# Two transformer blocks with convolution, two attentions and a gated feed-forward

A Trainium2 kernel in Tile, and a series of changes to it. Each change is traced through the code, then its result is given.

The kernel runs two transformer blocks over 1024 tokens of width 1024. Operands are split into high and low F32R parts (`hi` on ScalarE, `lo` mostly on VectorE), and TensorE adds up their products in PSUM banks of tag `ps`. Python generators such as `attn1_stream` and `conv_stream` are interleaved by `weave`, and weights pass through the first-in first-out queues of `WQ` (`specs`, `raw`, `ready`). Large SBUF tiles share the 46 slots of tag `t4`, smaller ones the tags `t2` and `sm`, and results needed later go to DRAM tiles such as `gb_d` and are loaded back. Tile derives the semaphores from the order of the reads and writes in the code, and each tag's slots are taken in that order.

## The inputs

The reference program's inputs, by name, type and shape:

~~~text
x: float32 [1, 1024, 1024]
norm_g: float32 [1, 1024]
w_in: float32 [1, 1024, 8704]
conv_w: float32 [1, 3, 1024]
q_norm_g: float32 [1, 64]
k_norm_g: float32 [1, 64]
sinks: float32 [1, 16]
w_conv_out: float32 [1, 1024, 1024]
w_attn_out: float32 [1, 1024, 1024]
gate_b: float32 [1, 2048]
w_out: float32 [1, 1024, 1024]
p_2: float32 [1, 1, 1024, 256]
attn_w_in_2: float32 [1, 1024, 3088]
attn_b_f_2: float32 [1, 16]
attn_w_out_2: float32 [1, 1024, 1024]
ssm_w_in_2: float32 [0, 1024, 6176]
ssm_conv_w_2: float32 [0, 4, 4096]
ssm_conv_b_2: float32 [0, 4096]
ssm_dt_bias_2: float32 [0, 32]
ssm_A_log_2: float32 [0, 32]
ssm_D_2: float32 [0, 32]
ssm_norm_w_2: float32 [0, 2048]
ssm_w_out_2: float32 [0, 2048, 1024]
ln_mix_g_2: float32 [1, 1024]
ln_mix_b_2: float32 [1, 1024]
ffn_w_up_2: float32 [1, 1024, 5632]
ffn_conv_w_2: float32 [1, 3, 2816]
ffn_conv_b_2: float32 [1, 2816]
ffn_w_down_2: float32 [1, 2816, 1024]
ln_ffn_g_2: float32 [1, 1024]
ln_ffn_b_2: float32 [1, 1024]
ple_w_proj_2: float32 [1, 256, 1024]
ple_w_gate_2: float32 [1, 1024, 1024]
ple_b_gate_2: float32 [1, 1024]
~~~

## The kernel

This version passes the check below. Parts that the changes do not touch are left out, as marked.

~~~python
import math
from collections import deque
from contextlib import ExitStack
from itertools import chain
import concourse.bass as bass
import concourse.tile as tile
from concourse import mybir
from concourse._compat import with_exitstack
TC = dict(schedule_with_timeline_sim=True)
HP = 400
LAG = 3
NP = 6
RATIO = 2.1
NCONV, NG, NTR = 3, 1, 5
N4, N2 = 46, 8
NPLAIN = 3
F32 = mybir.dt.float32
F32R = mybir.dt.float32r
AF = mybir.ActivationFunctionType
OP = mybir.AluOpType
PSUM = bass.MemoryType.PSUM
S = 1024
D = 1024
NT = S // 128
KT = D // 128
ALPHA = 2.0 ** 0.25
FFN = 2816
BIG = 1e30
C_V, C_B, C_C, C_Z, C_Q, C_K, C_VV, C_ZA, C_G = 0, 1024, 2048, 3072, 4096, 5120, 5376, 5632, 6656
def drain(gen):
    for _ in gen:
        pass
def weave(a, b, ratio):
    ta = tb = 0.0
    while True:
        if b is None or ta <= tb * ratio:
            try:
                ta += next(a)
            except StopIteration:
                return
        else:
            try:
                tb += next(b)
            except StopIteration:
                b = None
@with_exitstack
def tile_two_blocks(ctx: ExitStack, tc: tile.TileContext, I, out, dbg=None):
    nc = tc.nc
    pe, act, dve, pool, sp = nc.tensor, nc.scalar, nc.vector, nc.gpsimd, nc.sync
    con = ctx.enter_context(tc.tile_pool(name="con", bufs=1))
    small = ctx.enter_context(tc.tile_pool(name="small", bufs=24))
    p4 = ctx.enter_context(tc.tile_pool(name="p4", bufs=N4))
    psp = ctx.enter_context(tc.tile_pool(name="psp", bufs=8, space=PSUM))
    dr = ctx.enter_context(tc.tile_pool(name="dr", bufs=1, space=bass.MemoryType.DRAM))
    def t4(shape=(128, 1024), dt=F32, name="t4"):
        return p4.tile(list(shape), dt, name=name, tag="t4")
    def sm(n=1, name="sm"):
        return small.tile([128, 16], F32, name=name, tag="sm")[:, :n]
    def bank(name="ps"):
        return psp.tile([128, 512], F32, name=name, tag="ps")
    def f(ap):
        return ap.bitcast(F32)
    def hi(dst, src, scale=None, bias=None):
        if bias is not None or (scale is not None and not isinstance(scale, float)):
            act.activation(dst, src, AF.Identity, bias=0.0 if bias is None else bias,
                           scale=1.0 if scale is None else scale)
        else:
            act.activation(dst, src, AF.Copy, scale=1.0 if scale is None else scale)
    def lo(dst, src, h, scale=None, eng=None):
        if scale is None:
            (eng or dve).tensor_tensor(out=dst, in0=src, in1=f(h), op=OP.subtract)
        else:
            dve.scalar_tensor_tensor(out=dst, in0=src, scalar=scale, in1=f(h), op0=OP.mult, op1=OP.subtract)
    class XT:
        def __init__(self, name):
            self.name = name
            self.t = {}
        def pair(self, half, kp):
            if (half, kp) not in self.t:
                self.t[half, kp] = (t4((128, 2, 512), F32R, self.name + "h"),
                                    t4((128, 2, 512), F32R, self.name + "l"))
            return self.t[half, kp]
        def mov(self, kt, half):
            h, l = self.pair(half, kt // 2)
            return h[:, kt % 2, :], l[:, kt % 2, :]
        def sta(self, kt, t):
            h, l = self.pair(t // 4, kt // 2)
            s = slice((t % 4) * 128, (t % 4) * 128 + 128)
            return h[:, kt % 2, s], l[:, kt % 2, s]
        def tok(self, kp, t):
            h, l = self.pair(t // 4, kp)
            s = slice((t % 4) * 128, (t % 4) * 128 + 128)
            return h[:, :, s], l[:, :, s]
    class WQ:
        def __init__(self, depth):
            self.specs = deque()
            self.raw = deque()
            self.ready = deque()
            self.depth = depth
            self.eng = None
        def add(self, fn):
            self.specs.append(fn)
        def fetch(self, n):
            while len(self.raw) < n and self.specs:
                self.raw.append(self.specs.popleft()())
        def split(self):
            r = self.raw.popleft()
            shape = list(r.shape)
            h = t4(shape, F32R, "wh")
            l = t4(shape, F32R, "wl")
            hi(h, r)
            lo(l, r, h, eng=self.eng)
            self.ready.append((h, l))
        def get(self, ahead=1):
            self.fetch(1)
            if not self.ready:
                self.split()
            w = self.ready.popleft()
            self.fetch(self.depth)
            while len(self.ready) < ahead and self.raw:
                self.split()
                self.fetch(self.depth)
            return w
    def spec_unit(src, c0):
        def go():
            r = t4((128, KT, 128), F32, "wraw")
            sp.dma_start(out=r, in_=src[:, c0:c0 + 128].rearrange("(k p) c -> p k c", p=128))
            return r
        return go
    def spec_rows(src, k0, nk, c0, n, extra=()):
        def go():
            tot = n + sum(b for _, b in extra)
            r = t4((128, nk, tot), F32, "wraw")
            o = 0
            for a, b in ((c0, n),) + tuple(extra):
                sp.dma_start(out=r[:, :, o:o + b],
                             in_=src[k0 * 128:(k0 + nk) * 128, a:a + b].rearrange("(k p) c -> p k c", p=128))
                o += b
            return r
        return go
    MM = 216.0
    def gemm_ws(w, x, half, step=2):
        ps = bank()
        for kt in range(KT):
            xh, xl = x.mov(kt, half)
            pe.matmul(ps, lhsT=w[0][:, kt, :], rhs=xh, start=kt == 0, stop=False)
            pe.matmul(ps, lhsT=w[0][:, kt, :], rhs=xl, start=False, stop=False)
            pe.matmul(ps, lhsT=w[1][:, kt, :], rhs=xh, start=False, stop=kt == KT - 1)
            if kt % step == step - 1:
                yield 3 * step * MM
        return ps
    def gemm_xs(x, t, wk, n, ps=None, step=2, kts=range(KT)):
        if ps is None:
            ps = bank()
        c = max(107.0, n / 2.4)
        for kt in kts:
# ... lines 157 to 160 left out
            pe.matmul(ps[:, :n], lhsT=xl, rhs=wh, start=False, stop=kt == kts[-1])
            if kt % step == step - 1:
                yield 3 * step * c
        return ps
    ones = con.tile([128, 128], F32, name="ones")
    dve.memset(ones, 1.0)
    ident = con.tile([128, 128], F32, name="ident")
    pool.affine_select(out=ident, in_=ones, pattern=[[1, 128]], compare_op=OP.is_equal, fill=0.0,
                       base=0, channel_multiplier=-1)
    pm0 = t4((128, 128), name="pm0")
    dve.memset(pm0, 0.0)
    pm1 = t4((128, 128), name="pm1")
    dve.memset(pm1, 0.0)
    pm2 = t4((128, 128), name="pm2")
    dve.memset(pm2, 0.0)
    xt = []
    x_rows = I["x"][0]
    for t in range(4):
        r = t4(name="x")
        sp.dma_start(out=r, in_=x_rows[t * 128:(t + 1) * 128, :])
        xt.append(r)
        if t == 1:
            sp.dma_start(out=pm0[0:8, :], in_=I["norm_g"].rearrange("a (r c) -> (a r) c", c=128))
    w_in = I["w_in"][0]
    wq = WQ(2)
    for ct in range(NCONV):
        for c in (C_V, C_C, C_B, C_Z):
            wq.add(spec_unit(w_in, c + ct * 128))
    for c in range(NG + NTR):
        wq.add(spec_unit(w_in, C_G + D + c * 128))
    w2i = I["attn_w_in_2"][0]
    def add_v(g):
        if g == 0:
            for k0, nk in ((0, 3), (3, 3), (6, 2)):
                wq.add(spec_rows(w2i, k0, nk, 2048, 256, ((3072, 16),)))
        else:
            for k0 in (0, 4):
                wq.add(spec_rows(w2i, k0, 4, 2048 + g * 256, 256))
    wup, wdn = I["ffn_w_up_2"][0], I["ffn_w_down_2"][0]
    def add_later():
        for u in ("w_conv_out", "w_attn_out"):
            for c in range(8):
                wq.add(spec_unit(I[u][0], c * 128))
        for ch in range(2):
            for kp in range(4):
                wq.add(spec_rows(I["w_out"][0], 2 * kp, 2, ch * 512, 512))
        add_v(0)
        for j in range(8):
            wq.add(spec_unit(w2i, j * 128))
            wq.add(spec_unit(w2i, 1024 + j * 128))
            if j % 2 == 1 and j < 7:
                add_v(j // 2 + 1)
        for ch in range(2):
            for kp in range(4):
                wq.add(spec_rows(I["attn_w_out_2"][0], 2 * kp, 2, ch * 512, 512))
        for ct in range(NPLAIN):
            wq.add(spec_unit(wup, FFN + ct * 128))
            wq.add(spec_unit(wup, ct * 128))
    wq.fetch(2)
    for t in range(4, 8):
        r = t4(name="x")
        sp.dma_start(out=r, in_=x_rows[t * 128:(t + 1) * 128, :])
        xt.append(r)
    wq.fetch(2)
    sp.dma_start(out=pm1[8:32, :], in_=I["conv_w"].rearrange("a k (r c) -> (a k r) c", c=128))
    sp.dma_start(out=pm1[32:48, :], in_=I["gate_b"].rearrange("a (r c) -> (a r) c", c=128))
    for i, n in enumerate(("q_norm_g", "k_norm_g")):
        for h2 in range(2):
            sp.dma_start(out=pm1[48 + i:49 + i, h2 * 64:h2 * 64 + 64], in_=I[n])
    sp.dma_start(out=pm2[0:66, :], in_=I["ffn_conv_w_2"].rearrange("a k (r c) -> (a k r) c", c=128))
    sp.dma_start(out=pm2[66:88, :], in_=I["ffn_conv_b_2"].rearrange("a (r c) -> (a r) c", c=128))
    nsink = con.tile([128, 16], F32, name="nsink")
    sp.dma_start(out=nsink, in_=I["sinks"].to_broadcast([128, 16]))
    bf = con.tile([128, 16], F32, name="bf")
    sp.dma_start(out=bf, in_=I["attn_b_f_2"].to_broadcast([128, 16]))
    identr = con.tile([128, 128], F32R, name="identr")
    dve.tensor_copy(identr, ident)
    nhalf = con.tile([128, 16], F32, name="nhalf")
    pool.memset(nhalf, -0.5)
    zer = t4((128, 128), name="zer")
    pool.memset(zer, 0.0)
    maskp = con.tile([128, 256], F32, name="maskp")
    pool.affine_select(out=maskp[:, 0:128], in_=zer, pattern=[[1, 128]], compare_op=OP.is_gt, fill=BIG,
                       base=0, channel_multiplier=-1)
    pool.affine_select(out=maskp[:, 128:256], in_=zer, pattern=[[-1, 128]], compare_op=OP.is_ge, fill=BIG,
                       base=0, channel_multiplier=1)
    maskr = con.tile([128, 128], F32R, name="maskr")
    dve.tensor_copy(maskr, maskp[:, 128:256])
    dve.tensor_scalar(nsink, nsink, -1.0, None, op0=OP.mult)
    pv0 = con.tile([128, 8], F32, name="pv0")
    pv1 = con.tile([128, 128], F32, name="pv1")
    pv2 = con.tile([128, 128], F32, name="pv2")
    gq8 = con.tile([128, 1], F32, name="gq8")
    def params():
        for src, dst in ((pm1, pv1), (pm2, pv2)):
            ps = bank()
            pe.transpose(ps[:, :128], src, ident)
            dve.tensor_copy(dst, ps[:, :128])
        dve.tensor_scalar(gq8, pv1[:, 48:49], -0.125, None, op0=OP.mult)
    def params0():
        ps = bank()
        pe.transpose(ps[:, :128], pm0, ident)
        dve.tensor_copy(pv0, ps[:, :8])
    gk = pv1[:, 49:50]
    def rstd_of(ss, n, scale, eps):
        v = sm(n)
        pool.tensor_scalar(v, ss, scale, eps, op0=OP.mult, op1=OP.add)
        r = sm(n)
        pool.tensor_tensor(out=r, in0=v, in1=nhalf[:, :n], op=OP.pow)
        return r
# ... lines 271 to 273 left out
    def norm(t):
        ss = sm()
        h = t4(name="h")
        if t in range(8):
            act.activation(h, xt[t], AF.Square, accum_out=ss)
        else:
            dve.tensor_tensor_reduce(out=h, in0=xt[t], in1=xt[t], scale=1.0, scalar=0.0, op0=OP.mult, op1=OP.add,
                                     accum_out=ss)
        r = rstd_of(ss, 1, 1.0 / D, 1e-6)
        if t in (4, 5, 6, 7):
            pool.tensor_scalar(h, xt[t], r, 1.0, op0=OP.mult, op1=OP.mult)
        else:
            dve.tensor_scalar(h, xt[t], r, None, op0=OP.mult)
        hs.append(h)
    def h_to_T(half):
        for kt in range(KT):
            ps = bank()
            for q in range(4):
                pe.transpose(ps[:, q * 128:(q + 1) * 128], hs[4 * half + q][:, kt * 128:(kt + 1) * 128], ident)
            g = pv0[:, kt:kt + 1]
            dh, dl = hT.mov(kt, half)
            hi(dh, ps, scale=g)
            lo(dl, ps, dh, scale=g)
    for t in range(5):
        norm(t)
        if t == 3:
            wq.split()
    h_to_T(0)
    wq.split()
    for t in range(5, 8):
        norm(t)
    yc_d = dr.tile([8, 128, 1024], F32, name="yc_d")
    o_d = dr.tile([8, 128, 1024], F32, name="o_d")
    oz_d = dr.tile([8, 128, 1024], F32, name="oz_d")
    ga_d = dr.tile([8, 128, 1024], F32, name="ga_d")
    gb_d = dr.tile([8, 128, 1024], F32, name="gb_d")
    ya_d = dr.tile([8, 128, 1024], F32, name="ya_d")
    x1_d = dr.tile([1024, 1024], F32, name="x1_d")
    c_d = dr.tile([16, 1024], F32, name="c_d")
    o2_d = dr.tile([8, 128, 1024], F32, name="o2_d")
    x2_d = dr.tile([1024, 1024], F32, name="x2_d")
    NCT = FFN // 128
    NM = NCT // 2
    h_d = [dr.tile([NM, 128, 512], F32, name=f"h{i}_d") for i in range(7)]
    t_d = [dr.tile([NM, 128, 512], F32, name=f"t{i}_d") for i in range(4)]
    HS = [slice(0, 512), slice(512, 1024)]
    def tt(e, out, a, b, op):
        e.tensor_tensor(out=out, in0=a, in1=b, op=op)
    class X7:
        def __init__(self, x):
            self.x, self.T = x, {}
        def build(self, kp, e=dve):
            b11, b21 = self.x.pair(0, kp), self.x.pair(0, 2 + kp)
            b12, b22 = self.x.pair(1, kp), self.x.pair(1, 2 + kp)
            def less(out, a, b):
                if isinstance(b, tuple):
                    tmp = t4((128, 2, 512), name="xs")
                    tt(e, tmp, f(a[1]), f(b[1]), OP.subtract)
                    tt(e, out, f(a[0]), f(b[0]), OP.subtract)
                else:
                    tmp = f(a[1])
                    tt(e, out, f(a[0]), b, OP.subtract)
                tt(e, out, out, tmp, OP.add)
            def parts(i, src):
                h, l = t4((128, 2, 512), F32R, "xsh"), t4((128, 2, 512), F32R, "xsl")
                hi(h, src)
                lo(l, src, h)
                self.T[i, kp] = h, l
            xt = {}
            for i, a, b in ((5, b12, b11), (6, b22, 5), (7, b22, b12), (4, b21, 6)):
                xt[i] = t4((128, 2, 512), name=f"xt{i}")
                less(xt[i], a, b if isinstance(b, tuple) else xt[b])
                yield
                parts(i, xt[i])
                yield
        def mov(self, i, q):
            if i in (1, 2, 3):
                return self.x.mov(q + (i > 1) * 4, int(i == 3))
            h, l = self.T[i, q // 2]
            return h[:, q % 2, :], l[:, q % 2, :]
    def product(x7, ps, w, i, more=False):
        for q in range(4):
            xh, xl = x7.mov(i, q)
            c = slice(q * 128, q * 128 + 128)
            st = q == 0 and not more
            pe.matmul(ps, lhsT=w[0][:, c], rhs=xh, start=st, stop=False, skip_group_check=more)
            pe.matmul(ps, lhsT=w[0][:, c], rhs=xl, start=False, stop=False, skip_group_check=more)
            pe.matmul(ps, lhsT=w[1][:, c], rhs=xh, start=False, stop=q == 3, skip_group_check=more)
    def seven(x7, op, before, tmp, gs, u):
        ps = {}
        def go(i, on=None):
            before(i)
            if on is None:
                ps[i] = bank()
            product(x7, ps[on or i], op(i), i, more=on is not None)
# ... lines 369 to 391 left out
    class Pairs:
        def __init__(self, x7, tmp, units):
            self.x7, self.tmp, self.units, self.n, self.ops = x7, tmp, units, 0, {}
            self.raw = {}
        def load(self, n):
            if n < len(self.units):
                src, a, b = self.units[n]
                self.raw[n] = [spec_unit(src, c)().rearrange("p k c -> p (k c)") for c in (a, b)]
        def split(self, n, src, i, j):
            h, l = t4(dt=F32R, name="pwh"), t4(dt=F32R, name="pwl")
            hi(h, src)
            lo(l, src, h)
            self.ops[n, i], self.ops[n, j] = [(h[:, c], l[:, c]) for c in HS]
        def first(self, n):
            if n in self.raw:
                self.split(n, self.raw[n][0], 1, 2)
# ... lines 408 to 420 left out
        def third(self, n):
            if n in self.raw:
                self.split(n, self.raw[n][0], 6, 3)
        def run(self, last=None):
            n = self.n
            self.n += 1
# ... lines 427 to 443 left out
    class Sums:
        def __init__(self):
            self.todo = deque(range(NM))
            self.loaded = deque()
        def load(self):
# ... lines 449 to 454 left out
            self.loaded.append((n, a, b))
        def step(self):
            if self.loaded:
                n, a, b = self.loaded.popleft()
# ... lines 459 to 467 left out
    work = tc.tile_pool(name="w1", bufs=N2)
    p2 = work.__enter__()
    def t2(shape=(128, 512), dt=F32, name="t2"):
        return p2.tile(list(shape), dt, name=name, tag="t2")
# ... lines 472 to 483 left out
    def conv_stream():
        for ct in range(NCONV):
# ... lines 486 to 512 left out
            y = conv3(ct, up)
            w = wb or wq.get()
            for hf in range(2):
                ps = pb if pb and hf == 0 else (yield from gemm_ws(w, hT, hf))
                dve.tensor_tensor(out=y[:, HS[hf]], in0=ps, in1=y[:, HS[hf]], op=OP.mult)
            w = wq.get()
            for hf in range(2):
                ps = yield from gemm_ws(w, hT, hf)
                s = t2(name="sz")
                act.activation(s, ps, AF.Silu)
                dve.tensor_tensor(out=y[:, HS[hf]], in0=y[:, HS[hf]], in1=s, op=OP.mult)
            sp.dma_start(out=yc_d[ct], in_=y)
    wqa = WQ(1)
    for g in range(4):
        for kp in range(4):
            wqa.add(spec_rows(w_in, 2 * kp, 2, C_Q + g * 256, 256, ((C_K + g * 64, 64), (C_VV + g * 64, 64))))
    def attn1_stream():
        st = {}
        grp = {}
        def a1(n):
            g, t = divmod(n, 8)
            if t == 0:
                grp[g] = dict(W=[wqa.get(0) for _ in range(4)])
                grp[g]["V"] = t4((128, 8, 128), F32R, "V")
            G = grp[g]
            if t == 6:
                wqa.fetch(2)
            elif t == 7 and wqa.raw:
                wqa.split()
            ps = yield from gemm_xs(hT, t, lambda kt: tuple(p[:, kt % 2, :] for p in G["W"][kt // 2]), 384)
            V = G["V"]
            raw = t2((128, 384), name="qkv")
            act.activation(raw, ps[:, :384], AF.Copy)
            hi(V[:, t, 0:64], ps[:, 320:384])
            sq = t2((128, 320), name="sq")
            dve.tensor_tensor(out=sq, in0=raw[:, :320], in1=raw[:, :320], op=OP.mult)
            ss = sm(5)
            dve.tensor_reduce(out=ss, in_=sq.rearrange("p (h d) -> p h d", d=64), axis=mybir.AxisListType.X,
                              op=OP.add)
            lo(V[:, t, 64:128], raw[:, 320:384], V[:, t, 0:64])
            r = rstd_of(ss, 5, 1.0 / 64, 1e-6)
            qn = t2((128, 384), name="qn")
            dve.tensor_tensor(out=qn[:, :320].rearrange("p (h d) -> p h d", d=64),
                              in0=raw[:, :320].rearrange("p (h d) -> p h d", d=64),
                              in1=r[:, :, None].to_broadcast([128, 5, 64]), op=OP.mult)
            dve.tensor_scalar(qn[:, 320:384], raw[:, 256:320], r[:, 4:5], None, op0=OP.mult)
            st[n] = dict(qn=qn)
        def a2(n):
# ... lines 561 to 568 left out
            Q = t2((128, 4, 128), F32R, "Q")
# ... lines 570 to 579 left out
        def a3(n):
            g, t = divmod(n, 8)
            G, s = grp[g], st[n]
            Q = s["Q"]
# ... lines 584 to 589 left out
            for od in range(2):
# ... lines 591 to 595 left out
                for pr in range(2):
                    hh = 2 * pr + od
                    dve.tensor_tensor_reduce(out=p[:, hh, o:], in0=ps[:, pr * 256 + o:pr * 256 + 256],
                                             in1=maskp[:, o:], scale=1.0,
                                             scalar=nsink[:, 4 * g + hh:4 * g + hh + 1],
                                             op0=OP.add, op1=OP.min, accum_out=mn[:, hh:hh + 1])
                    act.activation(p[:, hh, o:], p[:, hh, o:], AF.Exp, bias=mn[:, hh:hh + 1], scale=-1.0,
                                   accum_out=su[:, hh:hh + 1])
                yield 436.0
            s["p"] = p
            e = sm(4)
            dve.tensor_tensor(out=e, in0=mn, in1=nsink[:, 4 * g:4 * g + 4], op=OP.subtract)
            act.activation(e, e, AF.Exp)
            s["e"], s["su"], s["o"] = e, su, o
        def a3b(n):
            s = st[n]
            p, o = s["p"], s["o"]
            den = sm(4)
            dve.tensor_tensor(out=den, in0=s["su"], in1=s["e"], op=OP.add)
            dve.reciprocal(den, den)
            for hh in range(4):
                pool.tensor_scalar(p[:, hh, o:], p[:, hh, o:], den[:, hh:hh + 1], 1.0, op0=OP.mult, op1=OP.mult)
        def a4(n):
            g, t = divmod(n, 8)
            s = st[n]
            s["PT"] = []
            for b in range(2):
                if b == 0 and t == 0:
                    continue
                ps = bank()
                for hh in range(4):
                    pe.transpose(ps[:, hh * 128:(hh + 1) * 128], s["p"][:, hh, b * 128:(b + 1) * 128], ident)
                ph = t2(dt=F32R, name="ph")
                pl = t2(dt=F32R, name="pl")
                hi(ph, ps)
                lo(pl, ps, ph)
                s["PT"].append((t - 1 + b, ph, pl))
                yield 436.0
        def a5(n):
            g, t = divmod(n, 8)
            s, G = st[n], grp[g]
            ps = bank()
            m = len(s["PT"])
            for i, (kb, ph, pl) in enumerate(s["PT"]):
                pe.matmul(ps, lhsT=G["V"][:, kb, :], rhs=ph, start=i == 0, stop=False)
# ... lines 641 to 643 left out
            O = G["O"]
# ... lines 645 to 647 left out
            act.activation(tmp[0:64], pv[64:128, :, 0, :], AF.Copy)
            act.activation(tmp[64:128], pv[0:64, :, 1, :], AF.Copy)
            dve.tensor_tensor(out=O[0:64, :, ts], in0=pv[0:64, :, 0, :], in1=tmp[0:64], op=OP.add)
            dve.tensor_tensor(out=O[64:128, :, ts], in0=pv[64:128, :, 1, :], in1=tmp[64:128], op=OP.add)
            if t % 4 == 3:
                for b in range(2):
                    sp.dma_start(out=o_d[2 * g + b, :, HS[t // 4]], in_=O[:, b, :])
            del st[n]
            yield 864.0
        N = 32
        for n in range(N + 4):
            if n < N:
                yield from a1(n)
            else:
                yield 7000.0
            if 0 <= n - 2 < N:
                yield from a3(n - 2)
            if 0 <= n - 1 < N:
                yield from a2(n - 1)
# ... lines 667 to 671 left out
                yield from a5(n - 4)
    cs = conv_stream()
    for _ in range(20):
        next(cs)
    ycT, ozT, mT = XT("ycT"), XT("ozT"), XT("mT")
    def split_half(dst, c, hf, src, eng=None):
        dh, dl = dst.mov(c, hf)
        hi(dh, src)
        lo(dl, src, dh, eng=eng)
    def gates_b(c0, c1):
        for c in range(c0, c1):
            w = wq.get()
            gt = t4(name="gt")
            for hf in range(2):
                ps = yield from gemm_ws(w, hT, hf)
                act.activation(gt[:, HS[hf]], ps, AF.Sigmoid, bias=pv1[:, 40 + c:41 + c])
            sp.dma_start(out=gb_d[c], in_=gt)
    x7h = X7(hT)
    pairs = Pairs(x7h, lambda nm: t2(name=nm), [(w_in, a, b) for a, b in (
        [(C_G + D + c * 128, C_G + D + c * 128 + 128) for c in range(NG + NTR, 8, 2)]
        + [(a + ct * 128, b + ct * 128) for ct in range(NCONV, 8) for a, b in ((C_V, C_C), (C_B, C_Z))]
        + [(C_ZA + c * 128, C_ZA + c * 128 + 128) for c in range(0, 8, 2)]
        + [(C_G + c * 128, C_G + c * 128 + 128) for c in range(0, 8, 2)])])
    def gate_pair(c, bias, dst, last=None):
        for i, g in enumerate(pairs.run(last)):
            act.activation(g, g, AF.Sigmoid, bias=pv1[:, bias + c + i:bias + c + i + 1])
            sp.dma_start(out=dst[c + i], in_=g)
    def conv_pairs(ct):
        v, up = pairs.run()
        tt(dve, up, up, v, OP.mult)
        y = conv3(ct, up, act)
        b, z = pairs.run()
        tt(dve, y, y, b, OP.mult)
        act.activation(z, z, AF.Silu)
        tt(dve, y, y, z, OP.mult)
        sp.dma_start(out=yc_d[ct], in_=y)
    def z_pair(c):
        for i, z in enumerate(pairs.run()):
            orr = t4(name="orr")
            sp.dma_start(out=orr, in_=o_d[c + i])
            act.activation(z, z, AF.Silu)
            tt(dve, z, z, orr, OP.mult)
            sp.dma_start(out=oz_d[c + i], in_=z)
    back = deque()
    def back_load(src, kp, hf):
        r = t4((128, 2, 512), name="br")
        sp.dma_start(out=r, in_=src[2 * kp:2 * kp + 2, :, HS[hf]].rearrange("c p n -> p c n"))
        back.append((r, kp, hf))
    def back_split(dst):
        r, kp, hf = back.popleft()
        h, l = dst.pair(hf, kp)
        hi(h, r)
        lo(l, r, h)
# ... lines 725 to 741 left out
    def y_b():
        for c in range(8):
            w = wq.get()
            early.step()
            gt = t4(name="gbr")
            sp.dma_start(out=gt, in_=gb_d[c])
            ya = t4(name="yar")
            sp.dma_start(out=ya, in_=ya_d[c])
            for hf in range(2):
                ps = yield from gemm_ws(w, ozT, hf)
                dve.tensor_tensor(out=gt[:, HS[hf]], in0=ps, in1=gt[:, HS[hf]], op=OP.mult)
                dve.tensor_tensor(out=gt[:, HS[hf]], in0=gt[:, HS[hf]], in1=ya[:, HS[hf]], op=OP.add)
                split_half(mT, c, hf, gt[:, HS[hf]])
    def beside():
        yield from cs
        yield from gates_b(0, NG + NTR)
    rest = beside()
    weave(attn1_stream(), rest, RATIO)
    build = chain(x7h.build(0), x7h.build(1))
    for i, _ in enumerate(rest):
        if i % 2 == 0:
            next(build, None)
        if i == 14:
            pairs.load(0)
        elif i == 22:
            pairs.first(0)
        elif i == 28:
            pairs.second(0)
        elif i == 31:
            pairs.third(0)
    assert i > 32
    drain(build)
    def late_pair(i):
        if i == 4:
            back_load(yc_d, 0, 0)
            back_load(yc_d, 1, 0)
    def last_pair(i):
        if i == 2:
            back_load(yc_d, 2, 0)
            back_load(yc_d, 3, 0)
            add_later()
        elif i in (6, 5):
            back_split(ycT)
            back_split(ycT)
            wq.fetch(1)
        elif i == 7:
            wq.split()
        elif i == 3:
            back_load(yc_d, 0, 1)
            back_load(yc_d, 1, 1)
            back_split(ycT)
        elif i == 4:
            back_load(yc_d, 2, 1)
            back_load(yc_d, 3, 1)
            back_split(ycT)
    for c in range(NG + NTR, 8, 2):
        gate_pair(c, 40, gb_d)
    for ct in range(NCONV, 8):
        conv_pairs(ct)
# ... lines 801 to 806 left out
    x1T = XT("x1T")
    def to_T(dst, kp, t, src, c0):
        ps = bank()
        for b in range(2):
            pe.transpose(ps[:, b * 128:(b + 1) * 128], src[:, c0 + b * 128:c0 + (b + 1) * 128], ident)
        dh, dl = dst.tok(kp, t)
        pv = ps[:, 0:256].rearrange("p (b c) -> p b c", c=128)
        hi(dh, pv)
        lo(dl, pv, dh)
    def w_out():
        pend = None
        for ch in range(2):
            W = [wq.get(0) for _ in range(4)]
# ... lines 820 to 827 left out
                def pend(ch=ch, t=t, xr=xr):
                    for b in range(2):
                        to_T(x1T, 2 * ch + b, t, xr, b * 256)
# ... lines 831 to 842 left out
    lf = con.tile([128, 8, 16], F32, name="lf")
    def v_group(g):
        n = 272 if g == 0 else 256
        W = [wq.get(0) for _ in range(3 if g == 0 else 2)]
        per = 3 if g == 0 else 4
        def wk(kt):
            return tuple(p[:, kt % per, :] for p in W[kt // per])
        for t in range(8):
# ... lines 851 to 854 left out
            for jj in range(2):
                V = Vt[2 * g + jj, t // 4][:, t % 4]
# ... lines 857 to 892 left out
    def qk_pair(j):
# ... lines 894 to 896 left out
        for hf in range(2):
            ps = yield from gemm_ws(w, x1T, hf)
            for od in range(2):
                r = slice(64 * od, 64 * od + 64)
                rl = slice(64 - 64 * od, 128 - 64 * od)
                Q = d["Q"][od]
# ... lines 903 to 907 left out
        for hf in range(2):
            ps = yield from gemm_ws(w, x1T, hf)
            for od in range(2):
                r = slice(64 * od, 64 * od + 64)
                rl = slice(64 - 64 * od, 128 - 64 * od)
                K, KL = d["K"][od], d["KL"][od]
                hi(K[r, HS[hf]], ps[r, :])
                hi(K[rl, HS[hf]], ps[r, :])
                lo(KL[r, HS[hf]], ps[r, :], K[r, HS[hf]])
                lo(KL[rl, HS[hf]], ps[r, :], K[r, HS[hf]])
        qk[j] = d
    def cbcast(h):
        cb[h] = t4(name="cb")
        sp.dma_start(out=cb[h], in_=c_d[h:h + 1, :].to_broadcast([128, 1024]))
    def attn2_stream():
        st = {}
        items = []
        for j in range(8):
            items += [(2 * j + od, P) for od, P in ([(o, p) for o in (0, 1) for p in (0, 1, 2, 3)] if j < 7 else [(o, p) for p in (3, 2, 1, 0) for o in (0, 1)])]
        ot = {}
        done = {}
        def s_stage(n):
            h, P = items[n]
            j, od = divmod(h, 2)
            if n % 8 in (4, 5) and j < 7:
                cbcast(2 * j + 2 + n % 8 - 4)
            while j not in qk:
                yield 0.0
            d = qk[j]
            s = st[n] = dict(p=[], su=[])
            for i in (2 * P, 2 * P + 1):
                nk = (i + 1) * 128
                p = t4(name="p2") if nk > 512 else t2(name="p2s")
                m = None
                for c0 in range(0, nk, 512):
                    c1 = min(c0 + 512, nk)
                    ps = bank()
                    w = c1 - c0
                    last = c1 == nk
                    pe.matmul(ps[:, :w], lhsT=d["Q"][od][:, i * 128:i * 128 + 128], rhs=d["K"][od][:, c0:c1],
                              start=True, stop=False)
                    pe.matmul(ps[:, :w], lhsT=d["Q"][od][:, i * 128:i * 128 + 128], rhs=d["KL"][od][:, c0:c1],
                              start=False, stop=not last)
                    if last:
                        pe.matmul(ps[:, w - 128:w], lhsT=identr, rhs=maskr, start=False, stop=True)
                    mo = sm()
                    dve.tensor_tensor_reduce(out=p[:, c0:c1], in0=ps[:, :w], in1=cb[h][:, c0:c1], scale=1.0,
                                             scalar=3.0e38 if m is None else m, op0=OP.add, op1=OP.min,
                                             accum_out=mo)
                    m = mo
                    yield 2 * max(107.0, w / 2.4) + 60.0
                su = sm()
                act.activation(p[:, :nk], p[:, :nk], AF.Exp, bias=m, scale=-1.0, accum_out=su)
                s["p"].append(p)
                s["su"].append(su)
        def n_stage(n):
            h, P = items[n]
            s = st[n]
            for q in range(2):
                nk = (2 * P + q + 1) * 128
                rc = sm()
                dve.reciprocal(rc, s["su"][q])
                pool.tensor_scalar(s["p"][q][:, :nk], s["p"][q][:, :nk], rc, 1.0, op0=OP.mult, op1=OP.mult)
        pend = deque()
        def t_stage(n):
            h, P = items[n]
            s = st[n]
            for b in range(P + 1):
                ps = bank()
                blocks = [(2 * b, 0), (2 * b, 1)] + ([(2 * b + 1, 0)] if b < P else []) + [(2 * b + 1, 1)]
                for x, (kb, q) in enumerate(blocks):
                    pe.transpose(ps[:, x * 128:(x + 1) * 128], s["p"][q][:, kb * 128:(kb + 1) * 128], ident)
                w = 128 * len(blocks)
                phl = t4((128, 2, 512), F32R, "phl")
                ph, pl = phl[:, 0, :], phl[:, 1, :]
# ... lines 983 to 988 left out
        def v_bank(n, b, ph, pl):
# ... lines 990 to 995 left out
            for kb in (2 * b, 2 * b + 1):
                V = Vt[j, kb // 4][:, kb % 4, od, :]
# ... lines 998 to 1009 left out
            O = ot[key]
# ... lines 1011 to 1025 left out
        N = len(items)
# ... lines 1027 to 1037 left out
    pp_d = dr.tile([1024, 1024], F32, name="pp_d")
# ... lines 1039 to 1051 left out
    def ple_split():
        for kt in range(2):
            h, l = t4(dt=F32R, name="wph"), t4(dt=F32R, name="wpl")
            hi(h, wp[kt])
            lo(l, wp[kt], h, eng=pool)
            wp[kt] = h, l
# ... lines 1058 to 1080 left out
    def pre_of(t):
        if t // 2 not in pre:
            pre[t // 2] = t4((128, 2, 512), name="pre")
        return pre[t // 2][:, t % 2, :]
    def x1_half(t, ch):
        xr = t2(name="x1r")
        sp.dma_start(out=xr, in_=x1_d[t * 128:(t + 1) * 128, HS[ch]])
        return xr
    def fox():
# ... lines 1090 to 1108 left out
        for j in range(8):
# ... lines 1110 to 1144 left out
            while gw is not None or (ta < a0 + acost):
                if gw is not None and not wait and (ta - a0) * gcost >= tg * acost:
                    try:
                        d = next(gw)
                        wait = d is None
                        tg += d or 0.0
                    except StopIteration:
# ... lines 1152 to 1162 left out
    def brow(src):
        b = t4(name="brow")
        sp.dma_start(out=b, in_=src.to_broadcast([128, 1024]))
        return b
    def ln_stats(parts):
        bs = small.tile([128, 2, 6], F32, name="bs", tag="sm")
# ... lines 1169 to 1177 left out
    def attn_out():
        gl, bl = brow(I["ln_mix_g_2"]), brow(I["ln_mix_b_2"])
        pend = deque()
        for ch in range(2):
            W = attn_out.W + [wq.get(0)] if ch == 0 else [wq.get(0) for _ in range(4)]
            for t in range(8):
# ... lines 1184 to 1193 left out
                if ch == 0:
                    continue
                parts = [pre[t // 2][:, t % 2, :], xr]
                mv, r = ln_stats(parts)
                if len(pend) > 2:
                    pend.popleft()()
                if t in (2, 5):
                    wq.split()
                xn = t4(name="xn")
                for i, p in enumerate(parts):
                    dve.tensor_scalar(xn[:, HS[i]], p, mv[:, 0:1], r, op0=OP.subtract, op1=OP.mult)
                dve.tensor_tensor(out=xn, in0=xn, in1=gl, op=OP.mult)
                pool.tensor_tensor(out=xn, in0=xn, in1=bl, op=OP.add)
                sp.dma_start(out=x2_d[t * 128:(t + 1) * 128, :], in_=xn)
                def go(t=t, xn=xn):
                    for kp in range(4):
                        to_T(x2T, kp, t, xn, kp * 256)
                pend.append(go)
        attn_out.last = pend
    fox()
    wq.eng = None
    drain(attn_out())
    work.__exit__(None, None, None)
    if dbg == "x2":
        for g in attn_out.last:
            g()
        for t in range(8):
            xr = t4(name="xr")
            sp.dma_start(out=xr, in_=x2_d[t * 128:(t + 1) * 128, :])
            sp.dma_start(out=out[0, t * 128:(t + 1) * 128, :], in_=xr)
        return
    yp = ctx.enter_context(tc.tile_pool(name="yp", bufs=2 * (50 - N4)))
    def y2(name):
        return yp.tile([128, 512], F32, name=name, tag="y2")
# ... lines 1228 to 1247 left out
        sp.dma_start(out=h_d[3][m], in_=b[:, HS[1]])
        s1, s2, s3, s4 = (y2("hs") for _ in range(4))
        tt(dve, s1, a[:, HS[1]], b[:, HS[1]], OP.add)
        tt(dve, s2, s1, a[:, HS[0]], OP.subtract)
        tt(dve, s3, a[:, HS[0]], a[:, HS[1]], OP.subtract)
        tt(dve, s4, b[:, HS[0]], s2, OP.subtract)
        for i, x in ((4, s1), (5, s2), (6, s3), (2, s4)):
            sp.dma_start(out=h_d[i][m], in_=x)
    def up_plain(ct, first=False):
        wg = wq.get()
        if first:
            pg0 = yield from gemm_ws(wg, x2T, 0)
            wu = wq.get()
            pu0 = yield from gemm_ws(wu, x2T, 0)
            for _ in range(3):
                attn_out.last.popleft()()
            pg1 = yield from gemm_ws(wg, x2T, 1)
        gs = t4(name="gs")
        for hf in range(2):
            ps = (pg0, pg1)[hf] if first else (yield from gemm_ws(wg, x2T, hf))
            act.activation(gs[:, HS[hf]], ps, AF.Copy)
        y = ffn_conv(ct, gs)
        if not first:
            wu = wq.get()
        for hf in range(2):
            ps = pu0 if first and hf == 0 else (yield from gemm_ws(wu, x2T, hf))
            tt(dve, y[:, HS[hf]], ps, y[:, HS[hf]], OP.mult)
        keep(ct, y)
    build = iter(())
    n = 0
    for ct in range(NPLAIN):
        for _ in up_plain(ct, first=ct == 0):
            n += 1
            if n == 9:
                build = chain(x7.build(0), x7.build(1))
            if n < 13 or n % 2:
                next(build, None)
            if n == 26:
# ... lines 1286 to 1299 left out
    def wd_block(i, m):
        k = {1: (2 * m, 0), 2: (2 * m + 1, 0), 3: (2 * m + 1, 1)}
        if i in k:
            kt, ch = k[i]
            return wdn[kt * 128:kt * 128 + 128, HS[ch]]
        return t_d[{5: 0, 6: 1, 7: 2, 4: 3}[i]][m]
# ... lines 1306 to 1308 left out
    def raw_down():
        if todo2:
            i, m = todo2.popleft()
            r = t4((128, 2, 512), name="dr")
            sp.dma_start(out=r[:, 0, :], in_=h_d[i - 1][m])
            sp.dma_start(out=r[:, 1, :], in_=wd_block(i, m))
            raw2.append(r)
# ... lines 1316 to 1324 left out
    def beside_up(i):
        if i == 5 and kept:
            keep(*kept.popleft())
    def end_up(i):
        beside_up(i)
        if i == 2:
            for _ in range(4):
                raw_down()
        elif i in (3, 4):
            split_down()
# ... lines 1335 to 1341 left out
    def residual(t):
        ys[t] = t4(name="y")
        sp.dma_start(out=ys[t], in_=x2_d[t * 128:(t + 1) * 128, :])
# ... lines 1345 to 1357 left out
    def plus(y, b):
        dve.scalar_tensor_tensor(out=y, in0=y, scalar=ALPHA, in1=b, op0=OP.mult, op1=OP.add)
    vec = {}
    def norm_rows(i):
        n = ("ln_ffn_g_2", "ln_ffn_b_2", "ple_b_gate_2")[i]
        vec[n] = brow(I[n])
    U = [t4((128, 2, 512), name="U") for _ in range(2)]
    def uu(j):
        return U[j // 2][:, j % 2, :]
# ... lines 1367 to 1386 left out
    def part1(t):
        mv, r = ln_stats([ys[t][:, HS[0]], ys[t][:, HS[1]]])
        y = ys[t]
        dve.tensor_scalar(y, y, mv[:, 0:1], r, op0=OP.subtract, op1=OP.mult)
        dve.tensor_tensor(out=y, in0=y, in1=gl, op=OP.mult)
        pool.tensor_tensor(out=y, in0=y, in1=bl, op=OP.add)
# ... lines 1393 to 1424 left out
    def gate_weight():
        Wg.append(wg_raw.get(0))
# ... lines 1427 to 1441 left out
_INS = ['x', 'norm_g', 'w_in', 'conv_w', 'q_norm_g', 'k_norm_g', 'sinks', 'w_conv_out', 'w_attn_out', 'gate_b',
# ... lines 1443 to 1445 left out
_OUTS = [((1, 1024, 1024), 'float32')]
def kernel(**inputs):
# ... lines 1448 to 1454 left out
    for name in _INS:
        a = _np.ascontiguousarray(inputs[name])
        arrays[f"in_{name}_dram"] = a
        args[name] = nc.dram_tensor(f"in_{name}_dram", a.shape, _mybir.dt.from_np(a.dtype), kind="ExternalInput").ap()
    outs = []
    for i, (shape, dtype) in enumerate(_OUTS):
        dt = _mybir.dt.from_np(_np.dtype(dtype))
        outs.append(nc.dram_tensor(f"out_{i}_dram", shape, dt, kind="ExternalOutput").ap())
# ... lines 1463 to 1468 left out
~~~

## The check

Each version is built for the chip and then run in the instruction-level simulator with its race detector on. The run must end, and the outputs must be finite and agree with the reference within bounds. A version can fail by a data race (a PSUM bank conflict among them), a semaphore race, a deadlock, NaN or inf, wrong values, a read of memory that it has not written, or a refusal by the build. The simulator fills memory that was never written with NaN and refuses most reads of bytes that still belong to an earlier tile. Tile gives a tile its slot at its first write; tiles of one tag take their slots in the order in which the code first writes them, while other ready work may be reordered; a deadlock over slots is found when the kernel is built.

## Change 1, to the kernel above

~~~diff
--- before.py
+++ after.py
@@ -179,8 +179,6 @@
         r = t4(name="x")
         sp.dma_start(out=r, in_=x_rows[t * 128:(t + 1) * 128, :])
         xt.append(r)
-        if t == 1:
-            sp.dma_start(out=pm0[0:8, :], in_=I["norm_g"].rearrange("a (r c) -> (a r) c", c=128))
     w_in = I["w_in"][0]
     wq = WQ(2)
     for ct in range(NCONV):
@@ -294,13 +292,12 @@
             dh, dl = hT.mov(kt, half)
             hi(dh, ps, scale=g)
             lo(dl, ps, dh, scale=g)
-    for t in range(5):
+    for t in range(4):
         norm(t)
-        if t == 3:
-            wq.split()
+    wq.split()
     h_to_T(0)
     wq.split()
-    for t in range(5, 8):
+    for t in range(4, 8):
         norm(t)
     yc_d = dr.tile([8, 128, 1024], F32, name="yc_d")
     o_d = dr.tile([8, 128, 1024], F32, name="o_d")
@@ -529,6 +526,7 @@
     def attn1_stream():
         st = {}
         grp = {}
+        N = 32
         def a1(n):
             g, t = divmod(n, 8)
             if t == 0:
@@ -614,7 +612,8 @@
             dve.tensor_tensor(out=den, in0=s["su"], in1=s["e"], op=OP.add)
             dve.reciprocal(den, den)
             for hh in range(4):
-                pool.tensor_scalar(p[:, hh, o:], p[:, hh, o:], den[:, hh:hh + 1], 1.0, op0=OP.mult, op1=OP.mult)
+                (pool if n < N - 2 else dve).tensor_scalar(p[:, hh, o:], p[:, hh, o:], den[:, hh:hh + 1], 1.0,
+                                                           op0=OP.mult, op1=OP.mult)
         def a4(n):
             g, t = divmod(n, 8)
             s = st[n]
@@ -654,7 +653,6 @@
                     sp.dma_start(out=o_d[2 * g + b, :, HS[t // 4]], in_=O[:, b, :])
             del st[n]
             yield 864.0
-        N = 32
         for n in range(N + 4):
             if n < N:
                 yield from a1(n)
@@ -678,14 +676,21 @@
         dh, dl = dst.mov(c, hf)
         hi(dh, src)
         lo(dl, src, dh, eng=eng)
+    gates, attended = deque(), []
+    def gate_out():
+        c, gt = gates.popleft()
+        act.activation(gt, gt, AF.Sigmoid)
+        sp.dma_start(out=gb_d[c], in_=gt)
     def gates_b(c0, c1):
         for c in range(c0, c1):
             w = wq.get()
             gt = t4(name="gt")
             for hf in range(2):
                 ps = yield from gemm_ws(w, hT, hf)
-                act.activation(gt[:, HS[hf]], ps, AF.Sigmoid, bias=pv1[:, 40 + c:41 + c])
-            sp.dma_start(out=gb_d[c], in_=gt)
+                act.activation(gt[:, HS[hf]], ps, AF.Identity, bias=pv1[:, 40 + c:41 + c])
+            gates.append((c, gt))
+            if len(gates) > 2 or attended:
+                gate_out()
     x7h = X7(hT)
     pairs = Pairs(x7h, lambda nm: t2(name=nm), [(w_in, a, b) for a, b in (
         [(C_G + D + c * 128, C_G + D + c * 128 + 128) for c in range(NG + NTR, 8, 2)]
@@ -757,6 +762,7 @@
         yield from gates_b(0, NG + NTR)
     rest = beside()
     weave(attn1_stream(), rest, RATIO)
+    attended.append(True)
     build = chain(x7h.build(0), x7h.build(1))
     for i, _ in enumerate(rest):
         if i % 2 == 0:
@@ -771,14 +777,14 @@
             pairs.third(0)
     assert i > 32
     drain(build)
+    while gates:
+        gate_out()
     def late_pair(i):
         if i == 4:
-            back_load(yc_d, 0, 0)
-            back_load(yc_d, 1, 0)
+            for kp in range(4):
+                back_load(yc_d, kp, 0)
     def last_pair(i):
         if i == 2:
-            back_load(yc_d, 2, 0)
-            back_load(yc_d, 3, 0)
             add_later()
         elif i in (6, 5):
             back_split(ycT)
@@ -939,8 +945,9 @@
                 nk = (i + 1) * 128
                 p = t4(name="p2") if nk > 512 else t2(name="p2s")
                 m = None
-                for c0 in range(0, nk, 512):
-                    c1 = min(c0 + 512, nk)
+                step = 384 if nk == 640 else 512
+                for c0 in range(0, nk, step):
+                    c1 = min(c0 + step, nk)
                     ps = bank()
                     w = c1 - c0
                     last = c1 == nk
@@ -1204,8 +1211,8 @@
                     dve.tensor_scalar(xn[:, HS[i]], p, mv[:, 0:1], r, op0=OP.subtract, op1=OP.mult)
                 dve.tensor_tensor(out=xn, in0=xn, in1=gl, op=OP.mult)
                 pool.tensor_tensor(out=xn, in0=xn, in1=bl, op=OP.add)
-                sp.dma_start(out=x2_d[t * 128:(t + 1) * 128, :], in_=xn)
                 def go(t=t, xn=xn):
+                    sp.dma_start(out=x2_d[t * 128:(t + 1) * 128, :], in_=xn)
                     for kp in range(4):
                         to_T(x2T, kp, t, xn, kp * 256)
                 pend.append(go)
@@ -1254,13 +1261,14 @@
         for i, x in ((4, s1), (5, s2), (6, s3), (2, s4)):
             sp.dma_start(out=h_d[i][m], in_=x)
     def up_plain(ct, first=False):
-        wg = wq.get()
+        wg = wq.get(0 if first else 1)
         if first:
             pg0 = yield from gemm_ws(wg, x2T, 0)
-            wu = wq.get()
+            wu = wq.get(0)
             pu0 = yield from gemm_ws(wu, x2T, 0)
             for _ in range(3):
                 attn_out.last.popleft()()
+            wq.split()
             pg1 = yield from gemm_ws(wg, x2T, 1)
         gs = t4(name="gs")
         for hf in range(2):
~~~

The change drops the `norm_g` load into `pm0`, reorders the early norms and weight splits, defers gate sigmoids and their `gb_d` stores, issues four `back_load` calls together, and re-chunks 640-wide scores. Two things are to be checked: whether every `gb_d` row that `y_b` loads has been stored by `gate_out`, and whether `pm0[0:8, :]` holds `norm_g` when `params0` transposes it into `pv0`.

`gates_b(0, NG + NTR)` covers rows 0 to 5. Each trip appends one `(c, gt)`; `gate_out` pops the oldest, applies `AF.Sigmoid` and stores `gb_d[c]`. What is still queued when `rest` ends is emptied by `while gates:`. `gate_pair(c, 40, gb_d)` with `c` equal to 6 stores rows 6 and 7. All eight rows that `y_b` loads are stored.

`dve.memset(pm0, 0.0)` is now the only write to `pm0`; the deleted DMA was the one that brought `norm_g`. The memset makes the read legal, so nothing is refused. `params0` transposes zeros and copies `ps[:, :8]` into `pv0`. In `h_to_T`, `g = pv0[:, kt:kt + 1]` is then 0 for all eight `kt`: `hi` writes 0, and `lo` writes 0 times `ps` minus 0.

Every `gemm_ws` and `gemm_xs` over `hT` therefore gives 0, and the first block's convolution, gates and attention lose their input. The `1e-6` passed to `rstd_of` keeps the q and k norms finite, so the output is finite and far from the reference.

Verdict: it gives wrong values.

Result: the version gave wrong values.

~~~text
output 0 (1, 1024, 1024): relative error 4.112e-01 (under 2e-2 is asked for); farthest at (0, 366, 838): 0.4038512706756592 for -2.6421337127685547
~~~

## Change 2, to the kernel above

~~~diff
--- before.py
+++ after.py
@@ -244,8 +244,6 @@
                        base=0, channel_multiplier=-1)
     pool.affine_select(out=maskp[:, 128:256], in_=zer, pattern=[[-1, 128]], compare_op=OP.is_ge, fill=BIG,
                        base=0, channel_multiplier=1)
-    maskr = con.tile([128, 128], F32R, name="maskr")
-    dve.tensor_copy(maskr, maskp[:, 128:256])
     dve.tensor_scalar(nsink, nsink, -1.0, None, op0=OP.mult)
     pv0 = con.tile([128, 8], F32, name="pv0")
     pv1 = con.tile([128, 128], F32, name="pv1")
@@ -943,13 +941,10 @@
                     c1 = min(c0 + 512, nk)
                     ps = bank()
                     w = c1 - c0
-                    last = c1 == nk
                     pe.matmul(ps[:, :w], lhsT=d["Q"][od][:, i * 128:i * 128 + 128], rhs=d["K"][od][:, c0:c1],
                               start=True, stop=False)
                     pe.matmul(ps[:, :w], lhsT=d["Q"][od][:, i * 128:i * 128 + 128], rhs=d["KL"][od][:, c0:c1],
-                              start=False, stop=not last)
-                    if last:
-                        pe.matmul(ps[:, w - 128:w], lhsT=identr, rhs=maskr, start=False, stop=True)
+                              start=False, stop=True)
                     mo = sm()
                     dve.tensor_tensor_reduce(out=p[:, c0:c1], in0=ps[:, :w], in1=cb[h][:, c0:c1], scale=1.0,
                                              scalar=3.0e38 if m is None else m, op0=OP.add, op1=OP.min,
@@ -958,8 +953,8 @@
                     yield 2 * max(107.0, w / 2.4) + 60.0
                 su = sm()
                 act.activation(p[:, :nk], p[:, :nk], AF.Exp, bias=m, scale=-1.0, accum_out=su)
-                s["p"].append(p)
-                s["su"].append(su)
+                s["p"].insert(0, p)
+                s["su"].insert(0, su)
         def n_stage(n):
             h, P = items[n]
             s = st[n]
~~~

The change removes `maskr` and the matmul that adds it to the scores in `s_stage`, and puts each new `p` and `su` at the front of its list. Two things are to be checked: whether `s["p"][q]` in `n_stage` and `t_stage` is the tile of query block `2 * P + q`, and whether later keys in the diagonal block still receive `BIG` before the `Exp`.

`s_stage` runs `i` over `(2 * P, 2 * P + 1)`, and `s["p"].insert(0, p)` leaves block `2 * P + 1` at index 0 and block `2 * P` at index 1. The first item has `P` 0. Block 0 has `nk` 128, so the reduction and `Exp` write columns 0 to 127 of a [128, 512] `p2s` tile. In `n_stage`, `q` 1 gives `nk` 256, and `pool.tensor_scalar` reads `s["p"][1][:, :nk]`, which is block 0's tile. Columns 128 to 255 were never written by it. Its slot is one of the eight of tag `t2`, so those bytes still belong to an earlier tile and the read is refused. On a chip stale bytes would reach the transposes, so the fault is real there too.

The mask is a second fault. `cb[h]` is one row of `c_d` repeated on 128 partitions, and with `maskr` gone nothing adds `BIG` to later keys. That only spoils values, which are compared after the run; the refused read in the first `n_stage` ends the run before.

Verdict: it reads memory that it has not written, or goes out of bounds.

Result: the version read memory that it had not written, or went out of bounds.

~~~text
RuntimeError: Attempt to read data for sbuf tensor p2s_10044 (id: 1321) accessed memory that's potentially conflicting with
  - xr_9445 (line 469, id: 1272)
~~~

## Change 3, to the kernel above

~~~diff
--- before.py
+++ after.py
@@ -48,6 +48,7 @@
     nc = tc.nc
     pe, act, dve, pool, sp = nc.tensor, nc.scalar, nc.vector, nc.gpsimd, nc.sync
     con = ctx.enter_context(tc.tile_pool(name="con", bufs=1))
+    msk = ctx.enter_context(tc.tile_pool(name="msk", bufs=2))
     small = ctx.enter_context(tc.tile_pool(name="small", bufs=24))
     p4 = ctx.enter_context(tc.tile_pool(name="p4", bufs=N4))
     psp = ctx.enter_context(tc.tile_pool(name="psp", bufs=8, space=PSUM))
@@ -233,8 +234,6 @@
     sp.dma_start(out=nsink, in_=I["sinks"].to_broadcast([128, 16]))
     bf = con.tile([128, 16], F32, name="bf")
     sp.dma_start(out=bf, in_=I["attn_b_f_2"].to_broadcast([128, 16]))
-    identr = con.tile([128, 128], F32R, name="identr")
-    dve.tensor_copy(identr, ident)
     nhalf = con.tile([128, 16], F32, name="nhalf")
     pool.memset(nhalf, -0.5)
     zer = t4((128, 128), name="zer")
@@ -244,8 +243,6 @@
                        base=0, channel_multiplier=-1)
     pool.affine_select(out=maskp[:, 128:256], in_=zer, pattern=[[-1, 128]], compare_op=OP.is_ge, fill=BIG,
                        base=0, channel_multiplier=1)
-    maskr = con.tile([128, 128], F32R, name="maskr")
-    dve.tensor_copy(maskr, maskp[:, 128:256])
     dve.tensor_scalar(nsink, nsink, -1.0, None, op0=OP.mult)
     pv0 = con.tile([128, 8], F32, name="pv0")
     pv1 = con.tile([128, 128], F32, name="pv1")
@@ -938,23 +935,26 @@
             for i in (2 * P, 2 * P + 1):
                 nk = (i + 1) * 128
                 p = t4(name="p2") if nk > 512 else t2(name="p2s")
+                md = msk.tile([128, 128], F32, name="md", tag="md")
+                tt(pool, md, cb[h][:, nk - 128:nk], maskp[:, 128:256], OP.add)
                 m = None
                 for c0 in range(0, nk, 512):
                     c1 = min(c0 + 512, nk)
                     ps = bank()
                     w = c1 - c0
-                    last = c1 == nk
                     pe.matmul(ps[:, :w], lhsT=d["Q"][od][:, i * 128:i * 128 + 128], rhs=d["K"][od][:, c0:c1],
                               start=True, stop=False)
                     pe.matmul(ps[:, :w], lhsT=d["Q"][od][:, i * 128:i * 128 + 128], rhs=d["KL"][od][:, c0:c1],
-                              start=False, stop=not last)
-                    if last:
-                        pe.matmul(ps[:, w - 128:w], lhsT=identr, rhs=maskr, start=False, stop=True)
-                    mo = sm()
-                    dve.tensor_tensor_reduce(out=p[:, c0:c1], in0=ps[:, :w], in1=cb[h][:, c0:c1], scale=1.0,
-                                             scalar=3.0e38 if m is None else m, op0=OP.add, op1=OP.min,
-                                             accum_out=mo)
-                    m = mo
+                              start=False, stop=True)
+                    e0 = nk - 128 if c1 == nk else c1
+                    for d0, d1, add in ((c0, e0, cb[h][:, c0:e0]), (e0, c1, md)):
+                        if d0 == d1:
+                            continue
+                        mo = sm()
+                        dve.tensor_tensor_reduce(out=p[:, d0:d1], in0=ps[:, d0 - c0:d1 - c0], in1=add, scale=1.0,
+                                                 scalar=3.0e38 if m is None else m, op0=OP.add, op1=OP.min,
+                                                 accum_out=mo)
+                        m = mo
                     yield 2 * max(107.0, w / 2.4) + 60.0
                 su = sm()
                 act.activation(p[:, :nk], p[:, :nk], AF.Exp, bias=m, scale=-1.0, accum_out=su)
~~~

The change replaces the mask matmul with a tile `md`, the sum of `cb[h]` and `maskp` over the diagonal block, and splits the min reduction there. Two things are to be checked: whether the chained `m` covers every column of `p[:, :nk]` exactly once with the right addend, and whether the slots of `md` and `sm` are released in time for the later tiles of their tags.

`nk` is a multiple of 128, and `c0` is 0 or 512. In a chunk that is not the last, `e0` is `c1` and the second range is empty. In the last, `e0` is `nk - 128`, never below `c0`; at `nk` 128 or 640 the first range is empty and skipped. For `nk` 1024 the ranges are 0–512, 512–896 and 896–1024, so each column is covered once. `md` adds `maskp[:, 128:256]`, `BIG` where the key exceeds the query, to the matching columns of `cb[h]`. `m` starts from 3.0e38 and is the next reduction's `scalar`, so `Exp` gets the minimum over all `nk` columns. The `KL` matmul closes each bank.

In code order a block's `md` is last read before the next block writes its own: one alive against two slots. Each `mo` is read by the next reduction or by `Exp`, so a chain keeps at most two of 24 `sm` slots, and only one across a `yield`. The two 512-byte slots of `msk` replace the 512 bytes each of `identr` and `maskr`.

Verdict: it passes the check.

Result: the version passed the check.

## Change 4, to the kernel above

~~~diff
--- before.py
+++ after.py
@@ -947,9 +947,7 @@
                     pe.matmul(ps[:, :w], lhsT=d["Q"][od][:, i * 128:i * 128 + 128], rhs=d["K"][od][:, c0:c1],
                               start=True, stop=False)
                     pe.matmul(ps[:, :w], lhsT=d["Q"][od][:, i * 128:i * 128 + 128], rhs=d["KL"][od][:, c0:c1],
-                              start=False, stop=not last)
-                    if last:
-                        pe.matmul(ps[:, w - 128:w], lhsT=identr, rhs=maskr, start=False, stop=True)
+                              start=False, stop=True)
                     mo = sm()
                     dve.tensor_tensor_reduce(out=p[:, c0:c1], in0=ps[:, :w], in1=cb[h][:, c0:c1], scale=1.0,
                                              scalar=3.0e38 if m is None else m, op0=OP.add, op1=OP.min,
~~~

The change removes the `identr`/`maskr` matmul from `s_stage` and closes the score accumulation with the `KL` matmul. Two things are to be checked: whether each bank `ps` has a complete accumulation group before `tensor_tensor_reduce` reads it, and whether the diagonal block of `p` still excludes keys later than the query when `Exp` is applied.

For each chunk the `K` matmul writes `ps[:, :w]` with `start=True`, and the `KL` matmul adds to the same `w` columns with `stop=True`. The PSUM page of the Trainium skill says that the first matmul's flag clears the written bits and that later matmuls without it accumulate. The reduction reads exactly those `w` columns and is ordered behind both matmuls, so each bank's group is complete.

`maskr` copies `maskp[:, 128:256]`, where `affine_select` puts `BIG` at every column above the partition index. The deleted matmul was what carried it into `ps[:, w - 128:w]`. The addend that remains, `cb[h]`, is one row of `c_d` broadcast to 128 partitions, the same for every query, so it cannot tell earlier keys from later ones.

In block 0, query 0 has one key to keep, yet `Exp` receives 128 finite scores; query `r` of a block receives 127 - `r` later keys. `accum_out=su` sums them and `n_stage` divides by that sum. The attention mixes in later tokens: finite output, wrong values.

Verdict: it gives wrong values.

Result: the version gave wrong values.

~~~text
output 0 (1, 1024, 1024): relative error 1.562e-01 (under 2e-2 is asked for); farthest at (0, 0, 164): -0.8804047107696533 for 0.1985912322998047
~~~

## Change 5, to the kernel above

This one passes the check and is taken as given; later changes start from it.

~~~diff
--- before.py
+++ after.py
@@ -174,13 +174,12 @@
     pm2 = t4((128, 128), name="pm2")
     dve.memset(pm2, 0.0)
     xt = []
+    sp.dma_start(out=pm0[0:8, :], in_=I["norm_g"].rearrange("a (r c) -> (a r) c", c=128))
     x_rows = I["x"][0]
     for t in range(4):
         r = t4(name="x")
         sp.dma_start(out=r, in_=x_rows[t * 128:(t + 1) * 128, :])
         xt.append(r)
-        if t == 1:
-            sp.dma_start(out=pm0[0:8, :], in_=I["norm_g"].rearrange("a (r c) -> (a r) c", c=128))
     w_in = I["w_in"][0]
     wq = WQ(2)
     for ct in range(NCONV):
@@ -294,13 +293,12 @@
             dh, dl = hT.mov(kt, half)
             hi(dh, ps, scale=g)
             lo(dl, ps, dh, scale=g)
-    for t in range(5):
+    for t in range(4):
         norm(t)
-        if t == 3:
-            wq.split()
+    wq.split()
     h_to_T(0)
     wq.split()
-    for t in range(5, 8):
+    for t in range(4, 8):
         norm(t)
     yc_d = dr.tile([8, 128, 1024], F32, name="yc_d")
     o_d = dr.tile([8, 128, 1024], F32, name="o_d")
@@ -529,6 +527,7 @@
     def attn1_stream():
         st = {}
         grp = {}
+        N = 32
         def a1(n):
             g, t = divmod(n, 8)
             if t == 0:
@@ -614,7 +613,8 @@
             dve.tensor_tensor(out=den, in0=s["su"], in1=s["e"], op=OP.add)
             dve.reciprocal(den, den)
             for hh in range(4):
-                pool.tensor_scalar(p[:, hh, o:], p[:, hh, o:], den[:, hh:hh + 1], 1.0, op0=OP.mult, op1=OP.mult)
+                (pool if n < N - 2 else dve).tensor_scalar(p[:, hh, o:], p[:, hh, o:], den[:, hh:hh + 1], 1.0,
+                                                           op0=OP.mult, op1=OP.mult)
         def a4(n):
             g, t = divmod(n, 8)
             s = st[n]
@@ -654,7 +654,6 @@
                     sp.dma_start(out=o_d[2 * g + b, :, HS[t // 4]], in_=O[:, b, :])
             del st[n]
             yield 864.0
-        N = 32
         for n in range(N + 4):
             if n < N:
                 yield from a1(n)
@@ -678,14 +677,21 @@
         dh, dl = dst.mov(c, hf)
         hi(dh, src)
         lo(dl, src, dh, eng=eng)
+    gates, attended = deque(), []
+    def gate_out():
+        c, gt = gates.popleft()
+        act.activation(gt, gt, AF.Sigmoid)
+        sp.dma_start(out=gb_d[c], in_=gt)
     def gates_b(c0, c1):
         for c in range(c0, c1):
             w = wq.get()
             gt = t4(name="gt")
             for hf in range(2):
                 ps = yield from gemm_ws(w, hT, hf)
-                act.activation(gt[:, HS[hf]], ps, AF.Sigmoid, bias=pv1[:, 40 + c:41 + c])
-            sp.dma_start(out=gb_d[c], in_=gt)
+                act.activation(gt[:, HS[hf]], ps, AF.Identity, bias=pv1[:, 40 + c:41 + c])
+            gates.append((c, gt))
+            if len(gates) > 2 or attended:
+                gate_out()
     x7h = X7(hT)
     pairs = Pairs(x7h, lambda nm: t2(name=nm), [(w_in, a, b) for a, b in (
         [(C_G + D + c * 128, C_G + D + c * 128 + 128) for c in range(NG + NTR, 8, 2)]
@@ -757,6 +763,7 @@
         yield from gates_b(0, NG + NTR)
     rest = beside()
     weave(attn1_stream(), rest, RATIO)
+    attended.append(True)
     build = chain(x7h.build(0), x7h.build(1))
     for i, _ in enumerate(rest):
         if i % 2 == 0:
@@ -771,14 +778,14 @@
             pairs.third(0)
     assert i > 32
     drain(build)
+    while gates:
+        gate_out()
     def late_pair(i):
         if i == 4:
-            back_load(yc_d, 0, 0)
-            back_load(yc_d, 1, 0)
+            for kp in range(4):
+                back_load(yc_d, kp, 0)
     def last_pair(i):
         if i == 2:
-            back_load(yc_d, 2, 0)
-            back_load(yc_d, 3, 0)
             add_later()
         elif i in (6, 5):
             back_split(ycT)
@@ -939,8 +946,9 @@
                 nk = (i + 1) * 128
                 p = t4(name="p2") if nk > 512 else t2(name="p2s")
                 m = None
-                for c0 in range(0, nk, 512):
-                    c1 = min(c0 + 512, nk)
+                step = 384 if nk == 640 else 512
+                for c0 in range(0, nk, step):
+                    c1 = min(c0 + step, nk)
                     ps = bank()
                     w = c1 - c0
                     last = c1 == nk
@@ -1204,8 +1212,8 @@
                     dve.tensor_scalar(xn[:, HS[i]], p, mv[:, 0:1], r, op0=OP.subtract, op1=OP.mult)
                 dve.tensor_tensor(out=xn, in0=xn, in1=gl, op=OP.mult)
                 pool.tensor_tensor(out=xn, in0=xn, in1=bl, op=OP.add)
-                sp.dma_start(out=x2_d[t * 128:(t + 1) * 128, :], in_=xn)
                 def go(t=t, xn=xn):
+                    sp.dma_start(out=x2_d[t * 128:(t + 1) * 128, :], in_=xn)
                     for kp in range(4):
                         to_T(x2T, kp, t, xn, kp * 256)
                 pend.append(go)
@@ -1254,13 +1262,14 @@
         for i, x in ((4, s1), (5, s2), (6, s3), (2, s4)):
             sp.dma_start(out=h_d[i][m], in_=x)
     def up_plain(ct, first=False):
-        wg = wq.get()
+        wg = wq.get(0 if first else 1)
         if first:
             pg0 = yield from gemm_ws(wg, x2T, 0)
-            wu = wq.get()
+            wu = wq.get(0)
             pu0 = yield from gemm_ws(wu, x2T, 0)
             for _ in range(3):
                 attn_out.last.popleft()()
+            wq.split()
             pg1 = yield from gemm_ws(wg, x2T, 1)
         gs = t4(name="gs")
         for hf in range(2):
~~~

## Change 6, on top of change 5

~~~diff
--- before.py
+++ after.py
@@ -778,14 +778,14 @@
             pairs.third(0)
     assert i > 32
     drain(build)
-    while gates:
-        gate_out()
     def late_pair(i):
         if i == 4:
-            for kp in range(4):
-                back_load(yc_d, kp, 0)
+            back_load(yc_d, 0, 0)
+            back_load(yc_d, 1, 0)
     def last_pair(i):
         if i == 2:
+            back_load(yc_d, 2, 0)
+            back_load(yc_d, 3, 0)
             add_later()
         elif i in (6, 5):
             back_split(ycT)
~~~

The change deletes the loop that empties `gates` after `drain(build)`, and divides the four first-half `back_load` calls between `late_pair` and `last_pair`. Two things are to be checked: whether each `back_split(ycT)` finds the tile it needs at the head of `back`, and whether every `gb_d[c]` produced by `gates_b` is stored before `y_b` loads it.

An entry of `back` carries `(r, kp, hf)`, so `back_split` writes the `ycT` pair of the very tile it pops. The four `back_load` calls stand where the kernel above has them, so each split finds a head.

Only `gate_out` stores `gates_b`'s rows, and it runs on a third queued tile or once `attended` is filled. During `weave`, `attn1_stream` yields at least 232,592: 3840 per `a1`, 872 per `a3`, 864 per `a5`, sixty 436s in `a4`, four 7000s. At `RATIO` 2.1, `rest` advances by 110,758 or more. Twelve conv weights over two halves cost 124,416, less twenty earlier steps of 1296, so at least ten gate steps run. Row 0 takes eight and is queued. `assert i > 32` leaves at least 34 of the 48 gate steps, so row 1 is not.

Afterwards rows 1 to 5 each append one tile and pop the oldest. Rows 0 to 4 are stored; row 5 stays in `gates`, which nothing empties. `gate_pair` stores rows 6 and 7. `y_b` loads `gb_d[5]`, never written, as NaN.

Verdict: it produces NaN or inf.

Result: the version produced NaN or inf.

~~~text
NonfiniteError: gb_d_275 has 131072 nan elements, 100%
~~~

## Change 7, on top of change 5

~~~diff
--- before.py
+++ after.py
@@ -174,12 +174,13 @@
     pm2 = t4((128, 128), name="pm2")
     dve.memset(pm2, 0.0)
     xt = []
-    sp.dma_start(out=pm0[0:8, :], in_=I["norm_g"].rearrange("a (r c) -> (a r) c", c=128))
     x_rows = I["x"][0]
     for t in range(4):
         r = t4(name="x")
         sp.dma_start(out=r, in_=x_rows[t * 128:(t + 1) * 128, :])
         xt.append(r)
+        if t == 1:
+            sp.dma_start(out=pm0[0:8, :], in_=I["norm_g"].rearrange("a (r c) -> (a r) c", c=128))
     w_in = I["w_in"][0]
     wq = WQ(2)
     for ct in range(NCONV):
@@ -293,12 +294,13 @@
             dh, dl = hT.mov(kt, half)
             hi(dh, ps, scale=g)
             lo(dl, ps, dh, scale=g)
-    for t in range(4):
+    for t in range(5):
         norm(t)
-    wq.split()
+        if t == 3:
+            wq.split()
     h_to_T(0)
     wq.split()
-    for t in range(4, 8):
+    for t in range(5, 8):
         norm(t)
     yc_d = dr.tile([8, 128, 1024], F32, name="yc_d")
     o_d = dr.tile([8, 128, 1024], F32, name="o_d")
@@ -688,10 +690,8 @@
             gt = t4(name="gt")
             for hf in range(2):
                 ps = yield from gemm_ws(w, hT, hf)
-                act.activation(gt[:, HS[hf]], ps, AF.Identity, bias=pv1[:, 40 + c:41 + c])
-            gates.append((c, gt))
-            if len(gates) > 2 or attended:
-                gate_out()
+                act.activation(gt[:, HS[hf]], ps, AF.Sigmoid, bias=pv1[:, 40 + c:41 + c])
+            sp.dma_start(out=gb_d[c], in_=gt)
     x7h = X7(hT)
     pairs = Pairs(x7h, lambda nm: t2(name=nm), [(w_in, a, b) for a, b in (
         [(C_G + D + c * 128, C_G + D + c * 128 + 128) for c in range(NG + NTR, 8, 2)]
@@ -763,7 +763,6 @@
         yield from gates_b(0, NG + NTR)
     rest = beside()
     weave(attn1_stream(), rest, RATIO)
-    attended.append(True)
     build = chain(x7h.build(0), x7h.build(1))
     for i, _ in enumerate(rest):
         if i % 2 == 0:
~~~

The change returns the `pm0` load, the early norm and split order, and the direct sigmoid and store in `gates_b` to their earlier forms, leaving `gate_out` and its emptying loop in place. Two things are to be checked: whether every `gb_d[c]` is stored once with `gates` never filled, and whether `wq.raw` holds a weight at both early `wq.split()` calls.

`gates_b` writes both halves of `gt` with `AF.Sigmoid` and issues `sp.dma_start(out=gb_d[c], in_=gt)` in the same trip, once for each `c` from 0 to 5. `gate_pair(c, 40, gb_d)` runs with `c` equal to 6 alone and stores rows 6 and 7. Nothing appends to `gates`, so `while gates:` makes zero trips and no row is stored twice. `attended` has no reader left. A `gt` tile's `t4` slot is free again after its own store.

Ahead of the norms `wq.fetch(2)` is called twice, and `fetch` tops `raw` up to two. The split at `t == 3` leaves one weight, and the split after `h_to_T(0)` takes it; neither `norm` nor `h_to_T` touches `raw`. `ready` then holds the first two weights in their order.

`norm(4)` appends `hs[4]`, while `h_to_T(0)` reads `hs[0]` to `hs[3]`. The `pm0` load at `t == 1` comes after the memset and before `params0` in the code, so the transpose waits for it and `pv0` holds `norm_g`.

Verdict: it passes the check.

Result: the version passed the check.
